# A change to a kernel

A Trainium2 kernel in Tile. Each change is traced through the code before it is run; then its result is given, and at the end why.

## The reference

~~~python
import math
import jax, jax.numpy as jnp
from jax import lax
import numpy as np
D_MODEL = 1024
BATCH = 1
SEQ = 2048
DEPTH = 1
GRID_W = 64
MIX_WIDTH = 2 * D_MODEL
HG_WIDTH = MIX_WIDTH // 2
HG_HEAD_DIM = 128
HG_HEADS = HG_WIDTH // HG_HEAD_DIM
HG_CHUNK = 32
NA_WIDTH = MIX_WIDTH - HG_WIDTH
NA_HEAD_DIM = 64
NA_HEADS = NA_WIDTH // NA_HEAD_DIM
NA_ROWS_MAX = 8
NA_KC = 16
NA_SPAN = 2 * NA_KC
IN_COLS = 5 * HG_WIDTH + 4 * NA_WIDTH
ADA_COLS = 3 * D_MODEL
DEEPNORM_ALPHA = (2 * DEPTH) ** 0.25
DEEPNORM_BETA = (8 * DEPTH) ** -0.25
LN_EPS = 1e-5
RMS_EPS = 1e-6
kernel_name = "hymba_hgrn2_natten_deepnorm_encoder"
def _layernorm(x):
    xf = x.astype(jnp.float32)
    mu = jnp.mean(xf, axis=-1, keepdims=True)
    var = jnp.mean(jnp.square(xf - mu), axis=-1, keepdims=True)
    return (xf - mu) * lax.rsqrt(var + LN_EPS)
def _rmsnorm(x, g):
    xf = x.astype(jnp.float32)
    return xf * lax.rsqrt(jnp.mean(jnp.square(xf), axis=-1, keepdims=True) + RMS_EPS) * g.astype(jnp.float32)
def _hgrn2_lower_bounds(lb_logits):
    p = jax.nn.softmax(lb_logits.astype(jnp.float32), axis=0)
    cs = jnp.cumsum(p, axis=0)
    return cs - cs[0:1]
def _hgrn2_chunk_scan(q, k, v, log_f):
    B, H, S, DK = q.shape
    DV = v.shape[-1]
    C = HG_CHUNK
    N = S // C
    q, k, log_f = (t.reshape(B, H, N, C, DK) for t in (q, k, log_f))
    v = v.reshape(B, H, N, C, DV)
    b = jnp.cumsum(log_f, axis=3)
    b_mid = b[:, :, :, C // 2 - 1:C // 2]
    b_last = b[:, :, :, C - 1:]
    scores = jnp.einsum('bhntd,bhnsd->bhnts', q * jnp.exp(b - b_mid), k * jnp.exp(b_mid - b))
    lower_tri = jnp.tril(jnp.ones((C, C), dtype=bool))
    scores = jnp.where(lower_tri, scores, 0.0)
    o_intra = jnp.einsum('bhnts,bhnsv->bhntv', scores, v)
    q_inter = q * jnp.exp(b)
    k_end = k * jnp.exp(b_last - b)
    decay = jnp.exp(b_last[:, :, :, 0])
    def step(state, xs):
        qc, kc, vc, dc = xs
        o = jnp.einsum('bhtd,bhdv->bhtv', qc, state)
        state = dc[..., None] * state + jnp.einsum('bhtd,bhtv->bhdv', kc, vc)
        return state, o
    xs = tuple(jnp.moveaxis(t, 2, 0) for t in (q_inter, k_end, v, decay))
    _, o_inter = lax.scan(step, jnp.zeros((B, H, DK, DV), q.dtype), xs)
    o = o_intra + jnp.moveaxis(o_inter, 0, 2)
    return o.reshape(B, H, S, DV)
def _hgrn2_branch(q_in, i_in, zf_fw, zf_bw, g_in, lb_fw, lb_bw, norm_g):
    B, S, _ = q_in.shape
    def heads(t):
        return t.astype(jnp.float32).reshape(B, S, HG_HEADS, HG_HEAD_DIM).transpose(0, 2, 1, 3)
    q = heads(q_in)
    v = heads(i_in)
    def direction(z, lb, flip):
        f = heads(lb + (1.0 - lb) * jax.nn.sigmoid(z.astype(jnp.float32)))
        qq, vv = q, v
        if flip:
            f, qq, vv = (jnp.flip(t, axis=2) for t in (f, q, v))
        o = _hgrn2_chunk_scan(qq, 1.0 - f, vv, jnp.log(f))
        return jnp.flip(o, axis=2) if flip else o
    o = direction(zf_fw, lb_fw, False) + direction(zf_bw, lb_bw, True)
    o = _rmsnorm(o.transpose(0, 2, 1, 3), norm_g).reshape(B, S, HG_WIDTH)
    return o.astype(g_in.dtype) * jax.nn.silu(g_in)
def _neighbourhood_attention(q, k, v, rpb):
    B, H, R, W, dh = q.shape
    KR = min(NA_ROWS_MAX, R)
    nqb = W // NA_KC
    qc = jnp.arange(W)
    cs = jnp.clip(qc - NA_KC // 2, 0, W - NA_KC)
    ks = jnp.minimum(cs[::NA_KC], W - NA_SPAN)
    key_cols = ks[:, None] + jnp.arange(NA_SPAN)
    qcols = qc.reshape(nqb, NA_KC)
    cs_b = cs.reshape(nqb, NA_KC)
    kc3 = key_cols[:, None, :]
    col_mask = (kc3 >= cs_b[:, :, None]) & (kc3 < cs_b[:, :, None] + NA_KC)
    col_off = jnp.clip(kc3 - qcols[:, :, None] + NA_KC - 1, 0, 2 * NA_KC - 2)
    col_bias = rpb.astype(jnp.float32)[:, :, col_off]
    scale = NA_HEAD_DIM ** -0.5
    def one_row(r):
        rs = jnp.clip(r - KR // 2, 0, R - KR)
        k_rows = lax.dynamic_slice_in_dim(k, rs, KR, axis=2)
        v_rows = lax.dynamic_slice_in_dim(v, rs, KR, axis=2)
        k_blk = jnp.take(k_rows, key_cols, axis=3)
        v_blk = jnp.take(v_rows, key_cols, axis=3)
        q_row = lax.dynamic_index_in_dim(q, r, axis=2, keepdims=False).reshape(B, H, nqb, NA_KC, dh)
        s = jnp.einsum('bhjqd,bhrjcd->bhjqrc', q_row, k_blk).astype(jnp.float32) * scale
        row_off = rs + jnp.arange(KR) - r + NA_ROWS_MAX - 1
        bias = jnp.take(col_bias, row_off, axis=1).transpose(0, 2, 3, 1, 4)
        s = jnp.where(col_mask[:, :, None, :], s + bias[None], -jnp.inf)
        p = jax.nn.softmax(s.reshape(B, H, nqb, NA_KC, KR * NA_SPAN), axis=-1)
        p = p.reshape(B, H, nqb, NA_KC, KR, NA_SPAN).astype(v.dtype)
        o = jnp.einsum('bhjqrc,bhrjcd->bhjqd', p, v_blk)
        return o.reshape(B, H, W, dh)
    return lax.map(one_row, jnp.arange(R))
def setup_inputs(seed: int = 0) -> dict:
    key = jax.random.key(seed)
    ks = jax.random.split(key, 12)
    f32 = jnp.float32
    x = jax.random.normal(ks[0], (BATCH, SEQ, D_MODEL), f32)
    c = jax.random.normal(ks[1], (BATCH, D_MODEL), f32)
    ada_w = jax.random.normal(ks[2], (DEPTH, D_MODEL, ADA_COLS), f32) * D_MODEL ** -0.5
    ada_b = jax.random.normal(ks[3], (DEPTH, ADA_COLS), f32) * 0.02
    w_in = jax.random.normal(ks[4], (DEPTH, D_MODEL, IN_COLS), f32) * D_MODEL ** -0.5
    lb_logits = jax.random.normal(ks[5], (2, DEPTH, HG_WIDTH), f32)
    hg_norm_g = 1.0 + 0.02 * jax.random.normal(ks[6], (DEPTH, HG_HEAD_DIM), f32)
    rpb = jax.random.normal(ks[7], (DEPTH, NA_HEADS, 2 * NA_ROWS_MAX - 1, 2 * NA_KC - 1), f32) * 0.1
    w_out = jax.random.normal(ks[8], (DEPTH, MIX_WIDTH, D_MODEL), f32) * (MIX_WIDTH ** -0.5 * DEEPNORM_BETA)
    ln_g = 1.0 + 0.02 * jax.random.normal(ks[9], (DEPTH, D_MODEL), f32)
    ln_b = 0.02 * jax.random.normal(ks[10], (DEPTH, D_MODEL), f32)
    return {"x": x, "c": c, "ada_w": ada_w, "ada_b": ada_b, "w_in": w_in, "lb_logits": lb_logits,
            "hg_norm_g": hg_norm_g, "rpb": rpb, "w_out": w_out, "ln_g": ln_g, "ln_b": ln_b}
def reference(x, c, ada_w, ada_b, w_in, lb_logits, hg_norm_g, rpb, w_out, ln_g, ln_b):
    B, S, D = x.shape
    R = S // GRID_W
    lb_fw_all = _hgrn2_lower_bounds(lb_logits[0])
    lb_bw_all = _hgrn2_lower_bounds(lb_logits[1])
    c_act = jax.nn.silu(c)
    split_pts = np.cumsum([HG_WIDTH] * 5 + [NA_WIDTH] * 3).tolist()
    def na_heads(t):
        return t.reshape(B, R, GRID_W, NA_HEADS, NA_HEAD_DIM).transpose(0, 3, 1, 2, 4)
    for l in range(DEPTH):
        mod = c_act @ ada_w[l] + ada_b[l]
        shift, scale, gate = jnp.split(mod, 3, axis=-1)
        h = (_layernorm(x) * (1.0 + scale[:, None, :]) + shift[:, None, :]).astype(x.dtype)
        proj = h @ w_in[l]
        q_h, i_h, zf_fw, zf_bw, g_h, q_n, k_n, v_n, g_n = jnp.split(proj, split_pts, axis=-1)
        y_hg = _hgrn2_branch(q_h, i_h, zf_fw, zf_bw, g_h, lb_fw_all[l], lb_bw_all[l], hg_norm_g[l])
        o_na = _neighbourhood_attention(na_heads(q_n), na_heads(k_n), na_heads(v_n), rpb[l])
        o_na = o_na.transpose(1, 0, 3, 2, 4).reshape(B, S, NA_WIDTH)
        y_na = o_na * jax.nn.silu(g_n)
        y = jnp.concatenate([y_hg, y_na], axis=-1) @ w_out[l]
        z = DEEPNORM_ALPHA * x + gate[:, None, :] * y
        x = (_layernorm(z) * ln_g[l] + ln_b[l]).astype(x.dtype)
    return x
_drawn_inputs = setup_inputs
def setup_inputs(seed=0):
    import zlib
    import numpy as np
    out = dict(_drawn_inputs(seed))
    spreads = {}
    factors = {'ada_b': 4.584, 'hg_norm_g': 68.912, 'rpb': 62.222, 'ln_g': 22.032, 'ln_b': 23.242}
    for name, (base, spread) in spreads.items():
        noise = np.random.default_rng([zlib.crc32(name.encode()), seed]).standard_normal(out[name].shape)
        drawn = base * np.exp(spread * noise) if base else spread * noise
        out[name] = __import__('jax').numpy.asarray(drawn.astype(out[name].dtype))
    for name, factor in factors.items():
        out[name] = (out[name] * factor).astype(out[name].dtype)
    return out
~~~

## The kernel

This version passes the check below. Parts that the changes do not touch are left out, as marked.

~~~python
import math
from contextlib import ExitStack, contextmanager
from itertools import chain
import concourse.bass as bass
import concourse.tile as tile
from concourse import mybir
from concourse.masks import make_identity
from concourse._compat import with_exitstack
F32 = mybir.dt.float32
F32R = mybir.dt.float32r
U32 = mybir.dt.uint32
AF = mybir.ActivationFunctionType
ALU = mybir.AluOpType
PSUM = bass.MemoryType.PSUM
D = 1024
SEQ = 2048
P = 128
KT = D // P
HALF = 1024
GRP = 512
NHEAD = 8
NPAIR = 8
GW = 64
# ... lines 24 to 27 left out
PRI = 1500
RMS_EPS = 1e-6
KS = (0, 8, 24, 32)
WR = 4
AHEAD = 10
@with_exitstack
def body(ctx: ExitStack, tc: tile.TileContext, t):
    nc = tc.nc
    dve, act, pool, pe = nc.vector, nc.scalar, nc.gpsimd, nc.tensor
    dma = nc.sync.dma_start
# ... lines 38 to 41 left out
    hp = main.enter_context(tc.tile_pool(name="hp", bufs=1))
    wp = main.enter_context(tc.tile_pool(name="wp", bufs=2))
# ... lines 44 to 46 left out
    def psum_phase(name, psb, pmap={}):
        with tc.tile_pool(name="p" + name, bufs=1, space=PSUM, reuse_waits="tile") as q:
# ... lines 49 to 51 left out
    def phase(name, bufs, smap={}):
        with tc.tile_pool(name=name, bufs=1, reuse_waits="tile") as p:
            cur.update(pool=p, bufs=bufs, smap=smap)
            yield
    def dram(name, shape, dt=F32):
        if name in t:
            return t[name]
        return nc.dram_tensor(name, shape, dt, kind="Internal").ap()
    yq = [dram(f"yq{i}", (16, P, 512)) for i in range(4)]
    part_d = dram("part_d", (12, P, 512))
    gate_d = dram("gate_d", (8, P))
    c_d = dram("c_d", (D,))
    hs = [dram(f"hs{k}", (P, 2, HALF)) for k in range(KT)]
# ... lines 65 to 72 stand in the diff
    tedge = dram("tedge", (NPAIR, 3, 16, 15, 2, 32))
    tint = dram("tint", (NPAIR, 3, 16, 22, 2, 32))
    cnt = [0]
    def nm(s):
        cnt[0] += 1
        return f"{s}_{cnt[0]}"
    def tl(tag, dt=F32, shape=None):
        if tag in cur["smap"]:
            tag = cur["smap"][tag]
            return sh.tile([P, 512], dt, tag=tag, name=nm(tag), bufs=SH[tag])
        return cur["pool"].tile([P, 512] if shape is None else shape, dt, tag=tag, name=nm(tag), bufs=cur["bufs"].get(tag, 1))
    def y_store(i, tok, yv, dma=dma):
# ... lines 85 to 88 left out
    def ps(tag="mx"):
        if tag == "pj":
            return pp.tile([P, 512], F32, tag=tag, name=nm("pj"))
        tag = cur["map"].get(tag, tag)
        return cur["psum"].tile([P, 512], F32, tag=tag, name=nm("ps"), bufs=cur["ps"][tag])
# ... lines 94 to 107 left out
    mod = {}
# ... lines 109 to 114 left out
        act.activation(r, c8, AF.Exp, scale=-1.0)
# ... lines 116 to 133 left out
    def gate_load(m):
        if m == 0:
            mod["h"] = [short(), short()]
            for i in range(2):
                dma(mod["h"][i], c_d[i * 512:(i + 1) * 512].rearrange("(o n) -> o n", o=1).to_broadcast([P, 512]))
        mod[m] = [tl("x"), tl("x")]
        for i in range(2):
            dma(mod[m][i], t["ada_g"][m][:, i * 512:(i + 1) * 512])
    def gate_sum(m):
        at = adab[:, 16 + m:17 + m]
        for i, dst in enumerate((gsum[:, m:m + 1], gatec[:, m:m + 1])):
            w = mod[m][i]
            pinned(dve.tensor_tensor_reduce(w, w, mod["h"][i], scale=1.0, scalar=at, op0=ALU.mult, op1=ALU.add, accum_out=dst))
            at = dst
        if m == KT - 1:
            dma(gate_d.rearrange("m p -> p m"), gatec)
# ... lines 150 to 155 left out
        act.activation(dst, l, AF.Exp, scale=-0.5)
# ... lines 157 to 161 left out
        xs = []
# ... lines 163 to 169 left out
    def x_stat(mv, xs, i, pin=lambda x: x):
        st = cp.tile([P, 2, 6], F32, tag="bnst", name=nm("bnst"), bufs=4)
        for a in range(2):
            pin(dve.bn_stats(st[:, a, :], xs[i][a]))
        dve.bn_aggr(mv[:, i, :], st)
    def x_rates(mv):
        r = cp.tile([P, 4], F32, tag="xr", name=nm("xr"), bufs=2)
        rstd_of(r, mv[:, :, 1])
        b = cp.tile([P, 4], F32, tag="xb", name=nm("xb"), bufs=2)
        dve.scalar_tensor_tensor(b, mv[:, :, 0], -1.0, r, op0=ALU.mult, op1=ALU.mult)
        return mv, r, b
    def x_mv():
        return cp.tile([P, 4, 2], F32, tag="xmv", name=nm("xmv"), bufs=2)
    def x_stats(xs, pin=lambda x: x):
        mv = x_mv()
        for i in range(4):
            x_stat(mv, xs, i, pin)
        return x_rates(mv)
    def x_scale(xs, how, a, on_act=2, rows=range(4), pin=lambda x: x):
# ... lines 189 to 199 left out
    def h_high(pt, k, hi, early=False):
        tmp = short()
        act.activation(tmp, pt, AF.Identity, scale=scale1[:, k:k + 1], bias=shift[:, k:k + 1])
# ... lines 203 to 209 left out
        dve.tensor_tensor(lo, tmp, hi, op=ALU.subtract)
    hts = {}
# ... lines 212 to 217 left out
        his, los = [], []
        with tc.high_priority(offset=pri):
            for i in range(nb):
                raw = raws() if raws else wp.tile([P, 512], F32, tag="wraw", name=nm("wr"), bufs=WR)
# ... lines 222 to 225 left out
                    hi = wp.tile([P, 512], F32R, tag="whi", name=nm("wh"), bufs=4)
                    lo = wp.tile([P, 512], F32R, tag="wlo", name=nm("wl"), bufs=4)
# ... lines 228 to 232 left out
    def proj_mm(pz, his, los, g, k):
        wh = his[k // 4][:, (k % 4) * P:(k % 4 + 1) * P]
        wl = los[k // 4][:, (k % 4) * P:(k % 4 + 1) * P]
        for n, (a, b) in enumerate(((wh, hts[g, k, 0]), (wh, hts[g, k, 1]), (wl, hts[g, k, 0]))):
            pe.matmul(pz, a, b, start=(k == 0 and n == 0), stop=(k == KT - 1 and n == 2))
    def vproj(src, dst, half, feed=None, fine=False):
        his, los = feed.take(4) if feed else load_split(lambda i: src[:, i * 512:(i + 1) * 512], 4)
        for t2 in range(2):
            pzs = [ps("pj"), ps("pj")]
# ... lines 242 to 269 left out
        pinned(dve.tensor_tensor(lbt, lg, lg, op=ALU.subtract))
# ... lines 271 to 291 left out
        act.activation(e, e, AF.Exp, scale=-1.0)
    def rms_out(u, g, o_sb, sg, tok, rest=False):
# ... lines 294 to 306 left out
        act.activation(r, pss, AF.Ln, scale=1.0 / 128.0, bias=eps_rms)
        act.activation(r, r, AF.Exp, scale=-0.5)
        dve.tensor_mul(r, r, o_sb)
        yv = tl("t")
        dve.tensor_tensor(yv, r, sg, op=ALU.mult)
# ... lines 312 to 314 left out
    HCOL = (("f", 2048), ("b", 3072), ("q", 0), ("i", 1024), ("g", 4096))
    KUS = 0.68
    def hgrn_dense(u, half, bygroup=False, reload=None, feed=None):
        st = {"e": {}, "q": {}, "v": {}, "sg": {}}
# ... lines 319 to 344 left out
        for gs in ((0,), (1,)) if bygroup else ((0, 1),):
# ... lines 346 to 349 left out
                    pz = ps("pj")
# ... lines 351 to 362 left out
    HTOT = 2 * len(HCOL) * KT * KUS
# ... lines 364 to 415 left out
            pu = ps("pu")
# ... lines 417 to 495 left out
            po = ps("po")
# ... lines 497 to 551 left out
        for _ in tail:
# ... lines 553 to 555 left out
    def hgrn_tail(u, half, sgs, ubs, decs, qibs, os_, decb_all):
        R = None
# ... lines 558 to 563 left out
        for g in (1, 0):
            po = os_[g]
            pend = []
            for b in range(3, -1, -1):
# ... lines 568 to 577 left out
                R = rn
# ... lines 579 to 624 left out
        for hh in range(2):
# ... lines 626 to 643 left out
    def bias_pair(p):
        src = nb_d[p * 15:(p + 1) * 15].rearrange("r (q m) -> r q m", m=64)
        pinned(dma(tint[p].rearrange("j q r h k -> r (j q) (h k)")[7:15], src[3:11]))
        pinned(dma(tedge[p].rearrange("j q r h k -> r (j q) (h k)"), src))
    JT = (0, 1, 1, 2)
    def table_ap(tab, nrow, jt, nq, row0, n):
        base = tab[jt, 0, row0, 0, 0:1]
        return bass.AP(tab.tensor, base.offset, [[64, nq], [nrow * 64, 16], [1, n * 64]])
    def load_bias(p, j, kind, pin=lambda x: x):
        bt = tl("bias", shape=[P, cur["bias"], 2, 32])
        bf = bt.rearrange("p a h k -> p (a h k)")
        jt = JT[j]
# ... lines 656 to 663 stand in the diff
            nc.gpsimd.dma_start(bf[0:64, 4 * 64:12 * 64], table_ap(tedge[p], 15, jt, 4, 0, 8))
            nc.gpsimd.dma_start(bf[64:128, 0:12 * 64], table_ap(tint[p], 22, jt, 4, 4, 12))
        return bt
    pbuf, pb_i = [], [0]
# ... lines 668 to 683 left out
        with tc.high_priority(offset=PRI):
# ... lines 685 to 687 left out
    NCOL = (("q", 5120), ("k", 6144), ("g", 8192))
    NCOL0 = (("k", 6144), ("q", 5120), ("g", 8192))
    def evac(pt):
        raw = tl("raw")
        with tc.high_priority(offset=PRI):
            act.activation(raw, pt, AF.Copy)
        return raw
    class Feed:
        def __init__(self, cts):
            self.cts, self.raws, self.tiles = cts, [], []
        def load(self, n):
            while len(self.raws) < min(n, len(self.cts)):
                wv = t["w_in"][self.cts[len(self.raws)]]
                with tc.high_priority(offset=PRI):
                    self.raws.append([])
                    for i in range(2):
                        raw = wp.tile([P, 512], F32, tag="wraw", name=nm("wr"), bufs=WR)
                        dma(raw, wv[:, i * 512:(i + 1) * 512])
                        self.raws[-1].append(raw)
        def split(self, n):
            self.load(n)
            while len(self.tiles) < min(n, len(self.cts)):
                self.tiles.append(([], []))
                for raw in self.raws[len(self.tiles) - 1]:
                    hi = wp.tile([P, 512], F32R, tag="whi", name=nm("wh"), bufs=4)
                    lo = wp.tile([P, 512], F32R, tag="wlo", name=nm("wl"), bufs=4)
                    tc.keep_in_program_order(act.activation(hi, raw, AF.Copy))
                    dve.tensor_tensor(lo, raw, hi, op=ALU.subtract)
                    for x, y in zip(self.tiles[-1], (hi, lo)):
                        x.append(y)
    class Chunks:
        def __init__(self, srcs):
            self.srcs, self.raws, self.tiles, self.taken, self.due = srcs, [], [], 0, []
        def load(self, n):
            while len(self.raws) < min(n, len(self.srcs)):
                with tc.high_priority(offset=PRI):
                    raw = wp.tile([P, 512], F32, tag="wraw", name=nm("wr"), bufs=WR)
                    dma(raw, self.srcs[len(self.raws)])
                    self.raws.append(raw)
        def split(self, ahead=WR):
            n = len(self.tiles)
            if n == len(self.srcs):
                return
            raw = self.raws[n]
            hi = wp.tile([P, 512], F32R, tag="whi", name=nm("wh"), bufs=4)
            lo = wp.tile([P, 512], F32R, tag="wlo", name=nm("wl"), bufs=4)
            pinned(act.activation(hi, raw, AF.Copy))
            dve.tensor_tensor(lo, raw, hi, op=ALU.subtract)
            self.tiles.append((hi, lo))
            self.load(n + 1 + ahead)
        def free(self, lag=2):
            self.due.append(lag)
        def tick(self):
            self.due = [n - 1 for n in self.due]
            while self.due and self.due[0] <= 0:
                self.due.pop(0)
                self.split()
        def take(self, n):
            self.taken += n
            return Part(self, self.taken - n, 0), Part(self, self.taken - n, 1)
    class Part:
        def __init__(self, feed, at, s):
            self.feed, self.at, self.s = feed, at, s
        def __getitem__(self, i):
# ... lines 752 to 787 stand in the diff
            for gs in ((0,), (1,)) if bygroup else ((0, 1),):
                for n, c in NCOL:
                    if feed:
                        i = feed.at
                        feed.at += 1
                        feed.split(i + 1)
                        feed.load(i + 2)
                        his, los = feed.tiles[i]
                    else:
                        wv = t["w_in"][(c + p * P) // P]
                        his, los = early.pop() if early else load_split(lambda i: wv[:, i * 512:(i + 1) * 512], 2)
                    for g in gs:
                        pz = ps("pj")
# ... lines 801 to 808 left out
    NLEN = 2 * len(NCOL) * KT * KUS
    VLEN = 8 * 2.9
# ... lines 811 to 814 left out
    TILE = ((0, 11), (4, 15), (12, 15), (20, 12))
# ... lines 816 to 818 left out
    KC, KW = (0, 8, 24, 40), (24, 32, 32, 24)
# ... lines 820 to 824 left out
              [(1, 3, 2), (2, 3, 2), (0, 3, 2), (3, 3, 2)], [(0, 2, 1), (3, 2, 1), (0, 2, 2), (3, 2, 2)]])
    keysets = []
    class Prep:
# ... lines 828 to 840 stand in the diff
            return self.bk[n] if R == 1 else self.raws[n][R - 2]
        def q(self, R):
            raw = self.src("q", R)
            rv = raw.rearrange("p (r j c) -> p j r c", j=4, c=16)[:, :, ::-1, :]
            a, b = tl("Q", F32R), tl("Q", F32R)
            av, bv = (z.rearrange("p (j r c) -> p j r c", j=4, c=16) for z in (a, b))
            keep = pinned if raw is self.bk.get("q") or self.keep else lambda x: x
# ... lines 848 to 852 left out
        def k(self, i):
            a, b, src, off = KPIECE[self.half][i]
            n = (b - a) * GW
            raw = (self.bk[src] if src in self.bk else self.raws["k"][src])[:, off:off + n]
            o = slice(a * GW, b * GW)
            top, bot = slice(0, 64), slice(64, 128)
            keys = keysets[self.p % len(keysets)]
            keep = pinned if src in self.bk or self.keep else lambda x: x
# ... lines 861 to 867 stand in the diff
            for i, (j, R, e) in enumerate(VROWS[self.half][c]):
                row, n = (TILE[R][0] + e * crows(R, j), crows(R, j))
                n = min(n, TILE[R][0] + TILE[R][1] - row) if j in (0, 3) else n
                src = nv_d[self.p // 2][row * GW + KC[j], self.p % 2 * P:self.p % 2 * P + 1]
                ins = dma(vt[0:n * KW[j], i * P:(i + 1) * P], bass.AP(src.tensor, src.offset, [[GW * 256, n], [256, KW[j]], [1, P]]))
                if self.p == 7 and c in (5, 6):
                    pinned(ins)
                self.V[row, j, n] = vt[0:n * KW[j], i * P:(i + 1) * P]
        def gate(self, R):
            raw = self.src("g", R)
            sg = tl("sg")
            keep = pinned if raw is self.bk.get("g") or self.keep else lambda x: x
            keep(act.activation(sg, raw, AF.Exp, scale=-1.0))
            sigmoid(sg)
            dve.tensor_tensor(sg, raw, sg, op=ALU.mult)
            self.sg[R] = sg
# ... lines 884 to 892 stand in the diff
                self.gate(0)
        def table(self, kind, j):
            key = kind, JT[j]
            if key not in self.bias:
                self.bias[key] = load_bias(self.p, j, kind, pinned if self.first else lambda x: x)
            return self.bias[key]
    class Natten:
        def __init__(self, st):
            self.st, self.p, self.half = st, st.p, st.half
            self.r_base = KBASE[self.half]
            self.po, self.left = {}, {}
            self.order = [(R, j) for R in ((1, 2, 3) if self.half else (0,)) for j in range(4)]
# ... lines 905 to 909 left out
            scs = [ps("sc"), ps("sc")]
# ... lines 911 to 970 left out
                self.po[R] = ps("po")
# ... lines 972 to 992 left out
    def prep_now(st):
        if st.p == 7:
            return {1: [(st.k, 3), (st.gate, 1)], 2: [(st.k, 4), (st.v, 7)], 4: [(st.table, "bot", 0), (st.gate, 2), (st.v, 5)], 5: [(st.q, 3), (st.v, 6)],
                    6: [(st.table, "bot", 1)], 7: [(st.table, "bot", 3)], 8: [(st.gate, 3)]}
        return {0: [(st.k, 3), (st.k, 4)], 1: [(st.q, 3), (st.gate, 2)], 2: [(st.v, 7), (st.v, 5), (st.v, 6)], 4: [(st.gate, 3), (st.table, "bot", 0)],
                6: [(st.table, "bot", 1)], 7: [(st.table, "bot", 3)]}
    def prep_next(st):
        return {0: [(st.fetch, "q")], 1: [(st.fetch, "k0")], 2: [(st.fetch, "k1")], 3: [(st.fetch, "g")], 4: [(st.q, 1)], 5: [(st.k, 0)],
# ... lines 1001 to 1007 stand in the diff
            now, later = prep_now(st), prep_next(nxt) if nxt else {}
        else:
            now, later = {0: [(st.table, "top", 3)]}, first_next(nxt) if nxt else {}
        extra = extra or {}
        for i, (R, j) in enumerate(n.order):
            pipe.append([n, R, j, n.scores(R, j)])
            if st.half and j == 2 and (R < 3 or nxt):
# ... lines 1015 to 1032 left out
    def turn(pipe, n):
        if len(pipe) >= n:
            m, r, j, ss = pipe[-n]
            pipe[-n][3] = m.turned(r, j, ss)
    SH = {"e": 8, "q": 4, "vt": 4, "gt": 2, "sg": 4, "bk": 4}
    HPS = ({"tr": 1, "pu": 1, "pa": 1, "pb": 1, "po": 2}, {"ss": "po", "pc": "po"})
    NPS = {"sc": 2, "pt": 2, "po": 2}
    HB = {"c": 3, "qi0": 1, "qi1": 2, "v": 2, "pm": 1, "ub": 1, "Sf": 5, "Sb": 5, "pd": 1, "dec": 4, "decb": 1, "dsuf": 1, "g": 3, "ei": 1, "de": 2, "ke": 1, "kx": 1, "qx": 1, "x": 4, "t": 2, "cl": 4, "rh": 1, "rl": 1}
# ... lines 1041 to 1048 stand in the diff
        dma(adab, t["ada_b"])
        ws = [([], []) for _ in NCOL0]
        wraw = [[tl("raw"), tl("raw")] for _ in NCOL0]
        feed = Chunks(first_srcs())
# ... lines 1053 to 1055 left out
        def w_split(i, a):
            hi, lo = tl(f"w{i}", F32R), tl("w2l" if i == 2 else f"w{i}", F32R)
# ... lines 1058 to 1062 left out
        xs, mvs, how, pts, tmps = {0: x_load(0)}, {0: x_mv()}, {}, {}, {}
# ... lines 1064 to 1084 left out
        def scale(g, a, n, rows=range(4)):
# ... lines 1086 to 1091 left out
        jobs = {
            (0, 0): [(w_split, 2, 0), (feed.split, 0)],
            (0, 1): [(mod_sum, 2), (feed.split, 0), (scale, 0, 1, 4), (mod_sum, 3)],
            (0, 2): [(mod_sum, 4)],
            (0, 3): [(w_split, 0, 1), (w_split, 1, 1), (w_split, 2, 1), (feed.split, 0)],
            (0, 4): [(mod_sum, 5), (mod_sum, 6)],
# ... lines 1098 to 1104 left out
        xs[1], mvs[1] = x_load(1, (0, 1)), x_mv()
# ... lines 1106 to 1109 left out
        xs[1] += x_load(1, (2, 3))
        acc = {(0, 0): ps("sc"), (1, 0): ps("sc"), (2, 0): ps("po")}
        values = vproj(t["w_v"][0], nv_d[0], 0, feed, True)
        rows = {n: [None, None] for n, _ in NCOL0}
# ... lines 1114 to 1120 stand in the diff
                hi, lo = (w[:, o:o + 512] for o in (a * 512, D + a * 512))
                act.activation(hi, fraw[a], AF.Copy)
                fourth[0].append(hi)
                fourth[1].append(lo)
# ... lines 1125 to 1127 left out
        def fourth_mm(pz, k, low):
            wh, wl = (w[k // 4][:, (k % 4) * P:(k % 4 + 1) * P] for w in fourth)
# ... lines 1130 to 1142 left out
        for n, (g, k) in enumerate(order):
            if (g, k) == (0, 7):
                pz = ps("po")
# ... lines 1146 to 1153 left out
            def ahead():
                if nxt:
                    turn_(*nxt)
                    high(*nxt)
                    low(*nxt)
# ... lines 1159 to 1170 left out
                acc.update({(2, 1): ps("po"), (0, 1): ps("sc"), (1, 1): ps("sc")})
# ... lines 1172 to 1176 left out
            if (g, k) == (0, 7):
# ... lines 1178 to 1183 left out
                first = evac(pz)
                next(values)
            else:
                next(values, None)
            if g:
                feed.tick()
# ... lines 1190 to 1203 stand in the diff
            st.v(c)
# ... lines 1205 to 1213 stand in the diff
            a, b = short(F32R), short(F32R)
            h_piece(xs[g], k, a, b)
# ... lines 1216 to 1247 stand in the diff
                wv = t["w_in"][NCOL[0][1] // P]
                early.append(load_split(lambda i: wv[:, i * 512:(i + 1) * 512], 2))
            yield x
        yield from dense
        yield from vstream(1)
    BTOT = NLEN + 2 * VLEN
# ... lines 1254 to 1259 left out
    def weave(mix, dense, total, steps, last=0, ahead=0.0, rest=False):
        got, done, cum = [], [0.0], 0.0
        def upto(x):
            while done[0] < x and not got:
                try:
                    done[0] += next(dense)
                except StopIteration as e:
                    got.append(e.value)
# ... lines 1268 to 1276 left out
        if last:
            for i, _ in enumerate(tail):
                upto(total * (share + (1 - share) * (i + 1) / last))
        upto(1e5 if rest else 1e9)
        return tail, None if rest else got[0]
    h_alloc()
# ... lines 1283 to 1291 stand in the diff
                hts[g, k, s] = hp.tile([P, GRP], F32R, tag=f"h{g}_{k}_{s}", name=nm("h"))
                dma(hts[g, k, s].bitcast(F32), hs[k][:, s, g * GRP:(g + 1) * GRP])
    with psum_phase("h", *HPS), phase("h", HB, SMH), tc.manual_schedule(engines={mybir.EngineType.PE}):
        hgrn_init()
        tail = iter(())
        for i in range(16):
            half, u = divmod(i, 8)
            if i < 15:
                nxt = hgrn_dense((i + 1) % 8, (i + 1) // 8, i in (6, 7), reload if i == 6 else None)
                tail, st = weave(hgrn(u, half, st, tail), nxt, HTOT, HSUM + (0 if i else 2))
            else:
                early = []
                raws, dense = natten_stream(0, 1, early=early)
# ... lines 1305 to 1324 left out
    def y_raw(tt, q, dma=dma):
        raw = wp.tile([P, 512], F32, tag="wraw", name=nm("yr"), bufs=WR)
# ... lines 1327 to 1329 left out
        raw = y_raw(tt, q)
        hi = wp.tile([P, 512], F32R, tag="whi", name=nm("yh"), bufs=4)
        lo = wp.tile([P, 512], F32R, tag="wlo", name=nm("yl"), bufs=4)
        act.activation(hi, raw, AF.Copy)
        eng.tensor_tensor(lo, raw, hi, op=ALU.subtract)
# ... lines 1335 to 1343 left out
                hi = wp.tile([P, 512], F32R, tag="whi", name=nm("yh"), bufs=4)
                lo = wp.tile([P, 512], F32R, tag="wlo", name=nm("yl"), bufs=4)
# ... lines 1346 to 1349 left out
        kk = slice(i * P, (i + 1) * P)
        yh, yl = yhl
        wh, wl = wo[q * 4 + i, n]
# ... lines 1353 to 1355 left out
    def part_mm(tt, bank="pj"):
        pz = ps(bank)
# ... lines 1358 to 1379 left out
        raw = tl(tag)
# ... lines 1381 to 1386 left out
        hi, lo = w2.get((name, i)) or w2_tiles(name, i, tag)
        act.activation(hi, w2raw[name, i], AF.Copy)
        dve.tensor_tensor(lo, w2raw[name, i], hi, op=ALU.subtract)
# ... lines 1390 to 1402 left out
        def __init__(self, a, b, cst):
            self.tt, self.part, self.cst = (a, b), a < 12, cst
            self.raw, self.hl, self.xt, self.st, self.mv, self.ran = {}, {}, {}, {}, {}, set()
        def fetch(self, name):
            for m, a, q in self.RAWS.get(name, ()):
                self.raw[m] = wp.tile([P, 512], F32, tag="wraw", name=nm("yr"), bufs=WR)
# ... lines 1409 to 1413 left out
                dve.tensor_tensor(r["S1"][:, SR], r["21"][:, SR], r["22a"][:, SR], op=ALU.add)
# ... lines 1415 to 1421 left out
            hi = wp.tile([P, 512], F32R, tag="whi", name=nm("yh"), bufs=4)
            lo = wp.tile([P, 512], F32R, tag="wlo", name=nm("yl"), bufs=4)
# ... lines 1424 to 1427 left out
            self.X, self.Y, self.Z, self.V = ps("X"), ps("Y"), ps("Z"), ps("V")
# ... lines 1429 to 1434 left out
        def three(self, bank, hl, kk, w, start=False, stop=False):
# ... lines 1436 to 1523 left out
    NE = 7
# ... lines 1525 to 1528 left out
        st = st0
# ... lines 1530 to 1532 left out
        for _ in range(4):
# ... lines 1534 to 1536 left out
        for _ in range(2):
# ... lines 1538 to 1724 left out
~~~

## The check

Each version is built for the chip and then run in the instruction-level simulator with its race detector on. The run must end, and the outputs must be finite and agree with the reference within bounds. A version can fail by a data race, a semaphore race, a deadlock, NaN or inf, wrong values, a read of memory that it has not written, or a refusal by the build. The simulator fills memory that was never written with NaN and refuses most reads of bytes that still belong to an earlier tile. Tile gives a tile its slot at its first write; tiles of one tag take their slots in the order in which the code first writes them, while other ready work may be reordered; a deadlock over slots is found when the kernel is built.

## Change 1, to the kernel above

~~~diff
--- before.py
+++ after.py
@@ -65,8 +65,8 @@
     op_d = [dram(f"op{i}", (P, HALF)) for i in range(NHEAD)]
     qb_d = [dram(f"qb{i}", (P, 2, HALF)) for i in range(NHEAD)]
     sg_d = [dram(f"sgd{i}", (P, HALF)) for i in range(NHEAD)]
-    nq_d = [dram(f"nq{i}", (P, 512)) for i in range(NPAIR)]
-    nk_d = [dram(f"nk{i}", (P, 768)) for i in range(NPAIR)]
+    nq_d = [dram(f"nq{i}", (P, HALF)) for i in range(NPAIR)]
+    nk_d = [dram(f"nk{i}", (P, HALF)) for i in range(NPAIR)]
     nv_d = [dram(f"nv{i}", (SEQ, 256)) for i in range(4)]
     ng_d = [dram(f"ng{i}", (P, 512)) for i in range(NPAIR)]
     nb_d = dram("nb_d", (120, 3072))
@@ -656,8 +656,8 @@
         if kind == "mid":
             pin(nc.gpsimd.dma_start(bf, table_ap(tint[p], 22, jt, 8, 0, 15)))
         elif kind == "top":
-            dma(bf[0:64, 0:11 * 64], table_ap(tint[p], 22, jt, 4, 4, 11))
-            dma(bf[64:128, 0:8 * 64], table_ap(tedge[p], 15, jt, 4, 4, 8))
+            nc.gpsimd.dma_start(bf[0:64, 0:11 * 64], table_ap(tint[p], 22, jt, 4, 4, 11))
+            nc.gpsimd.dma_start(bf[64:128, 0:8 * 64], table_ap(tedge[p], 15, jt, 4, 4, 8))
             pool.memset(bf[64:128, 8 * 64:11 * 64], BIG)
         else:
             pool.memset(bf[0:64, 0:4 * 64], BIG)
@@ -752,36 +752,39 @@
             return self.feed.tiles[self.at + i][self.s]
     def first_srcs():
         r = [t["w_v"][0][:, i * 512:(i + 1) * 512] for i in range(4)]
-        for u in range(1, 8):
-            if u % 2 == 0:
-                r += [t["w_v"][u // 2][:, i * 512:(i + 1) * 512] for i in range(4)]
-            r += [t["w_in"][c // P + u][:, i * 512:(i + 1) * 512] for _, c in NCOL0 for i in range(2)]
+        r += [t["w_in"][NCOL0[2][1] // P + 1][:, i * 512:(i + 1) * 512] for i in range(2)]
+        return r + [t["w_v"][1][:, i * 512:(i + 1) * 512] for i in range(4)]
+    SECOND = (2, "v2", 3, 4, 5, "v3", 6, 7)
+    def second_srcs():
+        r = []
+        for x in SECOND:
+            if x in ("v2", "v3"):
+                r += [t["w_v"][int(x[1])][:, i * 512:(i + 1) * 512] for i in range(4)]
+            else:
+                r += [t["w_in"][NCOL0[2][1] // P + x][:, i * 512:(i + 1) * 512] for i in range(2)]
         return r + [t["w_in"][c // P][:, i * 512:(i + 1) * 512] for _, c in HCOL for i in range(2)]
-    def first_stream(st, feed):
-        if st.p % 2 == 0:
-            for _ in vproj(t["w_v"][st.p // 2], nv_d[st.p // 2], 0, feed):
+    def gate_stream(st, feed, gs):
+        his, los = feed.take(2)
+        for g in gs:
+            pz = ps("pj")
+            for k in range(KT):
+                proj_mm(pz, his, los, g, k)
+                if k == KT - 1:
+                    st.raws["g"][g] = evac(pz)
+                    st.piece("g", g)
+                if g == 1 and k % 4 == 3:
+                    feed.free()
                 feed.tick()
-                yield 2.9
-        todo = []
-        for n, c in NCOL0:
-            his, los = feed.take(2)
-            for g in range(2):
-                if st.raws[n][g]:
-                    todo = [(n, g)]
-                    continue
-                pz = ps("pj")
-                for k in range(KT):
-                    proj_mm(pz, his, los, g, k)
-                    if k == KT - 1:
-                        st.raws[n][g] = evac(pz)
-                        todo = [(n, g)]
-                    if g == 1 and k % 4 == 3:
-                        feed.free()
+                yield KUS
+    def second_stream(preps, feed):
+        for x in SECOND:
+            if x in ("v2", "v3"):
+                for _ in vproj(t["w_v"][int(x[1])], nv_d[int(x[1])], 0, feed):
                     feed.tick()
-                    if k == 1 and todo:
-                        st.piece(*todo.pop())
-                    yield KUS
-        st.piece(*todo.pop())
+                    yield 2.9
+            else:
+                yield from gate_stream(preps[x], feed, (0, 1))
+        return (yield from hgrn_dense(0, 0, feed=feed))
     def natten_stream(p, half, feed=None, bygroup=False, early=None):
         raws = {n: [None, None] for n, _ in NCOL}
         def gen():
@@ -828,13 +831,18 @@
         def __init__(self, p, half, raws):
             self.p, self.half, self.raws = p, half, raws
             self.first = half and p == 0
-            self.keep = half and p in (0, 7)
+            self.keep = p in (0, 7) if half else p > 0
             self.Q, self.V, self.sg, self.bias, self.bk = {}, {}, {}, {}, {}
         def fetch(self, name):
-            store, n0, n1 = {"q": (nq_d, 0, 512), "g": (ng_d, 0, 512), "k0": (nk_d, 0, 512), "k1": (nk_d, 512, 768)}[name]
+            store, n0, n1 = {"q": (nq_d, 512, 1024), "g": (ng_d, 0, 512), "k0": (nk_d, 256, 768), "k1": (nk_d, 768, 1024)}[name]
             raw = tl("bk")
             dma(raw[:, 0:n1 - n0], store[self.p][:, n0:n1])
             self.bk[name] = raw
+        def fetch_top(self):
+            for n, g, store, n0, n1 in (("k", 0, nk_d, 0, 512), ("q", 0, nq_d, 0, 512), ("k", 1, nk_d, 512, 768)):
+                raw = tl("bk")
+                dma(raw[:, 0:n1 - n0], store[self.p][:, n0:n1])
+                self.raws[n][g] = raw
         def src(self, n, R):
             if self.half == 0:
                 return self.raws[n][0]
@@ -861,7 +869,7 @@
             for z, x, y in (("KA", top, bot), ("KB", bot, top)):
                 z = keys[z]
                 keep(act.activation(z[x, o], raw[x], AF.Copy))
-                (pinned if self.first and i < 3 else lambda x: x)((nc.gpsimd.dma_start if self.half else dma)(z[y, o].bitcast(F32), z[x, o].bitcast(F32)))
+                (pinned if self.first and i < 3 else lambda x: x)(nc.gpsimd.dma_start(z[y, o].bitcast(F32), z[x, o].bitcast(F32)))
                 dve.tensor_tensor(keys["KL"][x, o], raw[x], z[x, o], op=ALU.subtract)
         def v(self, c, tag=None):
             vt = tl(tag or ("V2" if c > 4 else "V"))
@@ -884,9 +892,9 @@
         def piece(self, n, g):
             if n == "k":
                 self.k(g)
-                dma(nk_d[self.p][:, 256:768] if g else nk_d[self.p][:, 0:256], self.raws[n][g] if g else self.raws[n][g][:, 256:512])
+                dma(nk_d[self.p][:, 512:1024] if g else nk_d[self.p][:, 256:512], self.raws[n][g] if g else self.raws[n][g][:, 256:512])
             elif g:
-                dma({"q": nq_d, "g": ng_d}[n][self.p], self.raws[n][g])
+                dma(nq_d[self.p][:, 512:1024] if n == "q" else ng_d[self.p], self.raws[n][g])
             elif n == "q":
                 self.q(0)
             else:
@@ -1001,7 +1009,8 @@
                 6: [(st.v, 0), (st.v, 1), (st.v, 2)], 7: [(st.q, 2)], 8: [(st.k, 1), (st.k, 2), (st.table, "mid", 0)],
                 10: [(st.v, 3), (st.v, 4), (st.table, "mid", 1)], 11: [(st.table, "mid", 3)] + ([(st.gate, 1)] if st.p < 7 else [])}
     def first_next(st):
-        return {0: [(st.v, 0)], 1: [(st.table, "top", 0), (st.v, 1)], 2: [(st.v, 2)], 3: [(st.table, "top", 1)]}
+        return {0: [(st.fetch_top,), (st.v, 0)], 1: [(st.table, "top", 0), (st.v, 1), (st.k, 0)], 2: [(st.v, 2), (st.k, 1), (st.q, 0)],
+                3: [(st.table, "top", 1)]}
     def natten_woven(st, nxt, pipe, extra=None, finish=False):
         n = Natten(st)
         if st.half:
@@ -1041,8 +1050,10 @@
     SB_ = {"ada": 4, "x": 16, "nb": 1}
     NB0 = {"V": 6, "pbuf": 4, "pt": 4, "yv": 1, "bias": 3, "x": 8, "s": 3}
     NB1 = {"V": 6, "pbuf": 4, "pt": 4, "bias": 3, "Q": 6}
+    SA_ = {"pu": 5, "s": 2}
+    SMA = {"raw": "e", "c": "q", "whole": "sg", "x": "sg", "part": "q", "vo": "vt", "T": "gt", "wr": "bk"}
     SMS = {"raw": "e", "s": "sg", "w0": "bk", "w1": "q", "w2": "vt", "w2l": "gt", "vo": "vt"}
-    SM0 = {"raw": "e", "Q": "q", "sg": "sg", "e": "e", "q": "q", "vo": "vt", "gt": "gt"}
+    SM0 = {"bk": "bk", "raw": "e", "Q": "q", "sg": "sg", "e": "e", "q": "q", "vo": "vt", "gt": "gt"}
     SMH = {"V0": "gt", "e": "e", "q": "q", "vo": "vt", "gt": "gt", "sg": "sg", "raw": "e", "bk": "bk"}
     SM1 = {"raw": "e", "sg": "sg", "vo": "vt", "yv": "vt", "bk": "bk", "V2": "q", "wr": "vt", "wr2": "gt", "wr3": "bk"}
     def startup():
@@ -1114,7 +1125,7 @@
         order = [(g, k) for g in range(2) for k in range(KT)]
         fourth, fraw = ([], []), [tl("raw"), tl("raw")]
         for a in range(2):
-            dma(fraw[a], t["w_in"][NCOL0[0][1] // P + 1][:, a * 512:(a + 1) * 512])
+            dma(fraw[a], t["w_in"][NCOL0[2][1] // P + 1][:, a * 512:(a + 1) * 512])
         def fourth_split():
             w = tl("ada", F32R, [P, 2 * D])
             for a in range(2):
@@ -1190,14 +1201,131 @@
         for _ in values:
             pass
         return rows, feed, first
-    def first_half(raws, feed, first):
-        st = Prep(0, 0, raws)
-        with tc.issue_after(mod["hi"].ins):
-            for n, g in (("k", 0), ("q", 0), ("q", 1), ("g", 1)):
-                st.piece(n, g)
-        with tc.issue_after(mod["vo"].ins):
-            st.piece("k", 1)
-            st.piece("g", 0)
+    AB = {"11": (0, 0), "12": (0, 4), "21": (1, 0), "22": (1, 4)}
+    def block_of(name, k, s):
+        if name in AB:
+            g, k0 = AB[name]
+            return hts[g, k0 + k, s]
+        return sums[name, k, s]
+    sums = {}
+    def sum_piece(k):
+        whole = {}
+        for name in ("21", "22", "11", "12"):
+            a = tl("whole")
+            pool.tensor_tensor(a, block_of(name, k, 0), block_of(name, k, 1), op=ALU.add)
+            whole[name] = a
+        for name, x, y, op in (("S1", "21", "22", ALU.add), ("S2", "S1", "11", ALU.subtract), ("S3", "11", "21", ALU.subtract), ("S4", "12", "S2", ALU.subtract)):
+            w = tl("part")
+            dve.tensor_tensor(w, whole[x], whole[y], op=op)
+            whole[name] = w
+            hi, lo = (tl(f"{name}_{k}_{s}", F32R) for s in range(2))
+            act.activation(hi, w, AF.Copy)
+            dve.tensor_tensor(lo, w, hi, op=ALU.subtract)
+            sums[name, k, 0], sums[name, k, 1] = hi, lo
+    class Pair:
+        ORDER = (("11", "B11"), ("S2", "T2"), ("12", "B21"), ("S3", "T3"), ("S1", "T1"), ("22", "T4"), ("S4", "B22"))
+        def __init__(self, cols, out):
+            self.cols, self.out = cols, out
+            self.raw, self.w = {}, {}
+        def load(self, odd):
+            with tc.high_priority(offset=PRI):
+                for n in ("B11", "B12", "B22", "B21"):
+                    ct, h = self.cols[n[2] == "2"], n[1] == "2"
+                    raw = tl("wr") if odd else wp.tile([P, 512], F32, tag="wraw", name=nm("wr"), bufs=WR)
+                    dma(raw, t["w_in"][ct][:, h * 512:(h + 1) * 512])
+                    self.raw[n] = raw
+        def combine(self, n):
+            r = self.raw
+            if n in ("T1", "T2"):
+                r[n] = tl("T")
+                x, y = {"T1": ("B12", "B11"), "T2": ("B22", "T1")}[n]
+                pool.tensor_tensor(r[n], r[x], r[y], op=ALU.subtract)
+            elif n == "T3":
+                pool.tensor_tensor(r["B12"], r["B22"], r["B12"], op=ALU.subtract)
+                r[n] = r["B12"]
+            else:
+                pool.tensor_tensor(r["T2"], r["B21"], r["T2"], op=ALU.subtract)
+                r[n] = r["T2"]
+        def prepare(self, j):
+            n = self.ORDER[j][1]
+            for m in {0: ("T1", "T2"), 2: ("T3",), 4: ("T4",)}.get(j, ()):
+                self.combine(m)
+            hi = wp.tile([P, 512], F32R, tag="whi", name=nm("wh"), bufs=4)
+            lo = wp.tile([P, 512], F32R, tag="wlo", name=nm("wl"), bufs=4)
+            act.activation(hi, self.raw[n], AF.Copy)
+            dve.tensor_tensor(lo, self.raw[n], hi, op=ALU.subtract)
+            self.w[j] = hi, lo
+        def product(self, j):
+            if j in (0, 4):
+                self.X = ps("sc")
+            if j in (1, 5):
+                self.Y = ps("po")
+            bank = self.Y if j in (1, 3, 5) else self.X
+            wh, wl = self.w.pop(j)
+            name = self.ORDER[j][0]
+            for k in range(4):
+                kk = slice(k * P, (k + 1) * P)
+                hh, hl = (block_of(name, k, s) for s in range(2))
+                for n, (a, b) in enumerate(((wh, hh), (wh, hl), (wl, hh))):
+                    pe.matmul(bank, a[:, kk], b, start=(j in (0, 1, 4, 5) and k == 0 and n == 0), stop=(k == 3 and n == 2), skip_group_check=True)
+            with tc.high_priority(offset=PRI):
+                if j == 0:
+                    self.p1 = tl("pu")
+                    act.activation(self.p1, bank, AF.Copy)
+                elif j in (1, 3):
+                    u = tl("pu")
+                    dve.tensor_tensor(u, bank, self.p1, op=ALU.add)
+                    self.u2, self.u3 = (u, None) if j == 1 else (self.u2, u)
+                else:
+                    c = tl("c")
+                    if j == 2:
+                        act.activation(c, bank, AF.Copy)
+                    else:
+                        dve.tensor_tensor(c, bank, self.u2 if j == 6 else self.u3, op=ALU.add)
+                    i, g = {2: (0, 0), 4: (1, 1), 5: (0, 1), 6: (1, 0)}[j]
+                    dma(self.out[i][:, g * GRP:(g + 1) * GRP], c)
+    def dense_half(preps, feed, first, second):
+        def ahead():
+            preps[1].raws["g"][0] = first
+            yield from gate_stream(preps[1], feed, (1,))
+            for _ in vproj(t["w_v"][1], nv_d[1], 0, feed):
+                feed.tick()
+                yield
+        col = dict(NCOL0)
+        pairs = [Pair((col["k"] // P + u, col["q"] // P + u), (nk_d[u], nq_d[u])) for u in range(1, 8)]
+        for i, _ in enumerate(ahead()):
+            if i in (0, 4, 8, 10):
+                sum_piece((0, 4, 8, 10).index(i))
+            if i == 8:
+                pairs[0].load(0)
+        pairs[1].load(1)
+        jobs = [(pr, j) for pr in pairs for j in range(7)]
+        AHD = 2
+        for n in range(AHD):
+            jobs[n][0].prepare(jobs[n][1])
+        for n, (pr, j) in enumerate(jobs):
+            if n + AHD < len(jobs):
+                jobs[n + AHD][0].prepare(jobs[n + AHD][1])
+            pr.product(j)
+            if j == 3 and n // 7 + 2 < len(pairs):
+                pairs[n // 7 + 2].load(n // 7 % 2)
+            if n == len(jobs) - 5:
+                second.load(WR)
+            if n >= len(jobs) - 2:
+                second.split(0)
+            if n % 4 == 3 and 1 <= n // 4 + 1 < 8:
+                bias_pair(n // 4 + 1)
+            if 8 <= n < 40 and n % 4 == 0:
+                gate_load(n // 4 - 2)
+            if 8 <= n < 40 and n % 4 == 3:
+                gate_sum(n // 4 - 2)
+    def first_half(preps, feed):
+        st = preps[0]
+        for n, g in (("k", 0), ("k", 1), ("q", 0), ("g", 0), ("q", 1), ("g", 1)):
+            st.piece(n, g)
+        preps[1].piece("g", 0)
+        for _ in range(WR - 2):
+            feed.split(0)
         for j in (0, 1):
             st.table("top", j)
         for c in range(3):
@@ -1205,9 +1333,14 @@
         pipe, xs = [], {}
         def rows(g):
             xs[g] = x_load(2 + g)
-        how = {}
-        def stats(g):
-            how[g] = x_stats(xs[g], pinned)
+        how, mvs = {}, {}
+        def stats(g, i):
+            if i == 0:
+                mvs[g] = x_mv()
+            for j in (i, i + 1):
+                x_stat(mvs[g], xs[g], j, pinned)
+            if i:
+                how[g] = x_rates(mvs[g])
         def scale(g, a):
             x_scale(xs[g], how[g], a, pin=pinned)
         def piece(g, k):
@@ -1216,32 +1349,36 @@
             dma(hs[k][:, 0, g * GRP:(g + 1) * GRP], a.bitcast(F32))
             dma(hs[k][:, 1, g * GRP:(g + 1) * GRP], b.bitcast(F32))
         slots = {i: [] for i in range(32)}
-        slots[0].append((bias_pair, 1))
-        for m in range(8):
-            slots[2 + m].append((gate_load, m))
-            slots[4 + m].append((gate_sum, m))
-        slots[5].append((lower_bounds,))
-        for g, i in ((0, 11), (1, 22)):
+        slots[1].append((lower_bounds,))
+        for g, i in ((0, 3), (1, 16)):
             slots[i].append((rows, g))
-            slots[i + 1].append((stats, g))
-            slots[i + 2 - g].append((scale, g, 0))
-            slots[i + 5 - g].append((scale, g, 1))
+            slots[i + 1].append((stats, g, 0))
+            slots[i + 2].append((stats, g, 2))
+            slots[i + 3].append((scale, g, 0))
+            slots[i + 6].append((scale, g, 1))
             for k in range(KT):
-                slots[i + 3 - g + k].append((piece, g, k))
-        for u in range(2, 8):
-            slots[4 * u - 6].append((bias_pair, u))
+                slots[i + 4 + k].append((piece, g, k))
+        got, done = [], [0.0]
+        dense = second_stream(preps, feed)
+        def upto(x):
+            while done[0] < x and not got:
+                try:
+                    done[0] += next(dense)
+                except StopIteration as e:
+                    got.append(e.value)
+        total, first = 6 * 2 * KT * KUS + 2 * VLEN + HTOT, 16.0
+        feed.load(WR + 4)
+        upto(first)
+        cum = 0
         for w in range(8):
             extra = {i: slots[4 * w + i] for i in range(4)}
-            if w < 7:
-                nxt = Prep(w + 1, 0, {n: [None, None] for n, _ in NCOL})
-                if w == 0:
-                    nxt.raws["k"][0] = first
-                dense, total, steps = first_stream(nxt, feed), NLEN + (0 if w % 2 == 0 else VLEN) - (0 if w else KT * KUS), 8
-            else:
-                nxt, dense, total, steps = None, hgrn_dense(0, 0, feed=feed), HTOT, 10
-            r = weave(natten_woven(st, nxt, pipe, extra, w == 7), dense, total, steps, ahead=0 if w else AHEAD * KUS)[1]
+            nxt = preps[w + 1] if w < 7 else None
+            for c in natten_woven(st, nxt, pipe, extra, w == 7):
+                cum += c
+                upto(first + (total - first) * cum / 66)
             st = nxt
-        return r
+        upto(1e9)
+        return got[0]
     def border_dense(dense, early):
         for i, x in enumerate(vstream(0)):
             if i == 6:
@@ -1283,9 +1420,13 @@
     with psum_phase("n0", NPS), tc.manual_schedule(engines={mybir.EngineType.PE}):
         with phase("st", SB_, SMS), tc.manual_schedule(engines={getattr(mybir.EngineType, e) for e in ("PE", "SP", "Activation", "DVE")}):
             raws, feed, first = startup()
+        with phase("sa", SA_, SMA):
+            preps = [Prep(u, 0, raws if u == 0 else {n: [None, None] for n, _ in NCOL}) for u in range(8)]
+            second = Chunks(second_srcs())
+            dense_half(preps, feed, first, second)
         with phase("n0", NB0, SM0):
             natten_init(4, 0)
-            st = first_half(raws, feed, first)
+            st = first_half(preps, second)
     def reload(g):
         for k in range(KT):
             for s in range(2):
~~~

### Trace

1. Hunks in order.
 - `nq_d`, `nk_d`: widened to 1024 columns.
 - `load_bias`, "top": two loads move from SP to the GpSimd queue.
 - `first_srcs` shrinks to 10 chunks; `second_srcs`, `gate_stream`, `second_stream` are new (tags wraw, whi, wlo, pj, e, sg).
 - `Prep`: `keep`, `fetch` offsets, new `fetch_top` (tag bk, 3 tiles), key copy on GpSimd, `piece` columns.
 - `first_next`: adds fetch_top, k(0), k(1), q(0).
 - New pools: `SA_`, `SMA`; `SM0` gains bk.
 - Startup's fourth weight becomes the gate column.
 - `sum_piece`, `Pair`, `dense_half`: a seven-product block multiply in banks sc and po.
 - `first_half`: slots redistributed, one long stream for all eight pairs.
 - Main: new phase "sa" between "st" and "n0".

2. DRAM columns. `nk_d` column now equals token. Old `k0` read 0:512 of a store that began at token 256, so tokens 256..767; new is 256:768. Old `k1` was tokens 768..1023; new is 768:1024. Old q was tokens 512..1023; new is 512:1024. For pair 0, `piece` writes k 256:512 and 512:1024 and q 512:1024, so all half-1 reads are covered. For pairs 1..7, `dma(self.out[i][:, g * GRP:(g + 1) * GRP], c)` writes both groups of both stores. `fetch_top` reads k 0:512, q 0:512, k 512:768. Tile 0 spans `(0, 11)` rows, 704 columns, and 512 + 192 lies inside 768. Closed.

3. Block algebra. `AB` gives A11 = (g0, k 0..3), A12 = (g0, k 4..7), A21 = (g1, k 0..3), A22 = (g1, k 4..7). `ct, h = self.cols[n[2] == "2"], n[1] == "2"` gives B with row = K half and column = k or q. S1 = A21+A22, S2 = S1-A11, S3 = A11-A21, S4 = A12-S2. T1 = B12-B11, T2 = B22-T1, T3 = B22-B12, T4 = B21-T2. Products:
 - j0, X = P1 = A11·B11; p1 copied.
 - j1, Y = P6 = S2·T2; u2 = P6+p1.
 - j2, X += A12·B21, so c = C11, stored at (0,0).
 - j3, Y += S3·T3; u3 = P6+P7+P1.
 - j4, new X = S1·T1; c = X+u3 = C22, stored at (1,1).
 - j5, new Y = A22·T4; c = Y+u3 = C21, stored at (0,1), column k, tokens g1.
 - j6, X += S4·B22; c = X+u2 = C12, stored at (1,0).
 The T4 sign is reversed from the usual form and is added, which matches. Correct.

4. Does accumulation survive the read between j0 and j2? `start` is true only for j in (0,1,4,5) with k==0, n==0. X and Y are separate banks, and Tile orders the copy against the j2 write. Banks: sc 2, po 2, pt 2, pj 2. Next pair's X takes the slot whose last reader is j2's copy. Closed.

5. In-place combines. T1 and T2 are made at j0. T3 overwrites B12 at prepare(2), after T1 read B12. T4 overwrites T2 at prepare(4), after prepare(1) split T2; B21 was split at prepare(2) and is only read. B22 stays intact for j6. Tag T maps to gt with 2 slots, two per pair, and the last use is prepare(5), before the next pair's prepare(0). Each `w` pair is popped in order; three live at most, whi has 4.

6. wraw in "sa". Feed has 10 chunks, all loaded once tile 5 is split. Pair 0 loads 4 raws at i == 8, behind them. Even pairs use wraw, odd pairs bk. `pairs[2].load(0)` stands at n=3 while pair 0's B22 is split by prepare(6) at n=4. Can that lock? The SP load waits for an ACT/DVE split that needs only raw B22 and whi/wlo slots freed by products 0..3. SP may hold a c store briefly, and c has 4 q slots. No cycle. At n=44 `second.load(WR)` follows pair 6's raws, whose B22 goes at n=46; `second.split(0)` at n=47, 48 brings two hi tiles, beside at most two of the jobs'. `first_half` then splits two more: 4.

7. Feed ticks. gate_stream(1,) frees at k=3 and k=7; with lag 2 the first split falls at k=4 and the second after vproj's first step. Is tile 9 read before that? The old stream had the same timing whenever an even pair's vproj followed a gate column, with the same `free` and `tick`. The lines of vproj are left out; nothing shows a change here.

8. Tag e (8). Pair 0 has 6 raws, `first` is the 7th, gate 1 group 1 the 8th. `SMA` sends whole and x to sg, c and part to q, so e is not asked for more until n0 drains it. Exactly 8.

9. sum_piece: four `whole` in sg's 4 slots; four `part` in q's 4, S2 still live for S4. It runs at i = 0, 4, 8, 10 for k = 0..3, all before the first product. Gate loads use 2 x slots at n=8+4m and are summed at n=11+4m; m runs 0..7. The two `short` tiles for `mod["h"]` fit `"s": 2`, if short takes tag s (left out). bias_pair covers 1..7 at n=3..27.

10. Tag sg (4) in n0. Done-time at the start of window w is about 16 + 18.2w. Gate x's group 0 lands near 5, 39, 50, 61, 95, 106 for x=2..7; windows end near 34, 52, 71, 89, 107. Live at 50: 1,2,3,4. At 61: 2,3,4,5. At 106: 4,5,6,7. Four each time, never five. V data: nv_d[2] is done at 34, needed in window 3; nv_d[3] at 90, needed in window 5.

11. Tag q (4). HGRN's q column now runs near 133..144, all but its end inside window 6, while Q of pairs 6 and 7 ask for four slots from the end of i=2. The evacuation of group 0 (139) is coded before pair 7's Q and finds a free slot; it is pair 7's second Q tile, and the evacuation of group 1 behind it, that need pair 6's Q released, that is scores j=3 at i=3. Does PE reach it? Group 1 takes the second pj bank and ends near 144; i=2 ends near 139, and scores for i=3 are coded before the next `upto`. The third pj bank is wanted only after 144. PE therefore reaches the scores. Whether some pinned ACT work sits in between is in left-out lines. Tight, no cycle shown.

12. Space. "sa": 32 sum tiles (64 KiB) + pu 10 + s 4 = 78 KiB = 79,872 bytes. Resident: h 65,536, shared 53,248, wp 24,576, in all 143,360; sum 223,232 bytes, against about 212,992 in the Trainium skill's SBUF size table. Does the passing code contradict this? Startup has ada 4×8 KiB + x 16×2 KiB = 64 KiB plus `nb`, and NB0 has V 12, x 16, s 6, bias, yv, pbuf 4, pt 4 and key sets. With full-width pbuf and pt and two key sets that would also reach near 78 KiB. The shapes of those, of nb and of the constants are left out, so the true limit of this build cannot be fixed from print. The risk stays open.

13. Engine legality: GpSimd operands are all SBUF; PSUM is read by ACT and DVE, one PSUM input each. GpSimd DMAs here neither cast nor transpose. `mvs` replaces x_stats with the same calls; scale(g,1) at i+6 precedes pieces k≥4 at i+8.

14. Weighing. The algebra, columns and order hold. The riskiest new access is the accumulation into X after its read, closed by `start=(j in (0, 1, 4, 5) ...)`. What remains is the space of "sa" first (refusal), then a slot cycle in tag q. Neither is established, since the passing phases appear to be of similar size. A pass is forecast.

Verdict before the run: it passes the check (chance of passing: 75 in 100).

### Result

The version passed the check. It also gave the right result on a Trainium2 chip.

## Why change 1 passed

A near version produced NaN or inf:

~~~text
NonfiniteError: tint has 32768 nan elements, 72.72727272727273%
~~~

From that version to this one:

~~~diff
--- before.py
+++ after.py
@@ -1314,5 +1314,5 @@
             if n >= len(jobs) - 2:
                 second.split(0)
-            if n % 4 == 3 and 2 <= n // 4 + 1 < 8:
+            if n % 4 == 3 and 1 <= n // 4 + 1 < 8:
                 bias_pair(n // 4 + 1)
             if 8 <= n < 40 and n % 4 == 0:
~~~

Dropping the old `slots[0].append((bias_pair, 1))` and the `bias_pair` loop over `range(2, 8)` leaves `dense_half` as the only printed writer of `tint` and `tedge` for pairs 1 to 7. The guard `if n % 4 == 3 and 1 <= n // 4 + 1 < 8` fires at n = 3, 7, ..., 27 and so gives pairs 1, 2, ..., 7. All of these come before `first_half`, where `first_next` asks for `(st.table, "top", 0)` of the next pair.

The near version began at 2, so n = 3 wrote nothing for pair 1. Its message fits the first "top" load of that pair, `table_ap(tint[p], 22, jt, 4, 4, 11)`. That load reads 4 · 16 · 11 · 64 = 45,056 elements, in four windows of eleven rows, from rows 4 to 14 up to rows 7 to 17. `bias_pair` writes rows `[7:15]`, eight of the eleven in each window, or 32,768 elements, which is 72.727 %. Rows 4 to 6 and 15 to 17 were evidently filled elsewhere, in lines left out.

The message does not name the pair; it must be pair 1, since only its call differs between the version that failed and the one that passed. The rule comes from the code and the message: DRAM scratch needs its writer before its first reader. The block product also holds: X and Y restart only at `j in (0, 1, 4, 5)`, and the Trainium skill's PSUM page allows a synchronised read in mid-group.

The trace in hindsight. The forecast was right. Step 9 touched the deciding place with "bias_pair covers 1..7 at n=3..27", which recounts correctly, but it named no reader and did not treat the count as the main risk. Steps 3 and 4 soundly close the algebra and the accumulation.

Step 12's doubt is settled: the build accepted a printed sum of 223,232 bytes. That is above the SBUF page's approximate 212,992 usable and below its 229,376 active, so the two disagree for this build. Step 11's slot doubt is settled too; no deadlock was found. Steps 7, 9 (the tag of `short`), 11 and 12 rested partly on left-out lines.

To carry over. When calls that fill DRAM scratch per index move from one schedule to another, list the indices the new guard produces at its first and last trips, and match each one to its first reader.
